# Finer split of the input projection: six parts instead of five, with the modulation-tile schedule, GpSimd operand slots and PSUM use numbers refitted

A Trainium2 kernel in raw Bass, reviewed for correctness before it was run.

## The reference

~~~python
import jax, jax.numpy as jnp
from jax import lax
import numpy as np
D_MODEL = 2048
BATCH = 1
SEQ = 256
DEPTH = 1
CHUNK = 64
Q_BLOCK = 128
MIX_WIDTH = D_MODEL
EPS = 1e-6
MLA_HEADS = 8
MLA_Q_LORA = 512
MLA_KV_LORA = 256
MLA_NOPE = 128
MLA_ROPE = 64
MLA_V = 128
ROPE_BASE = 10000.0
SB_HEADS = 8
SB_DIM = 64
FOX_HEADS = 8
FOX_DIM = 64
IN_SIZES = (MLA_Q_LORA, MLA_KV_LORA, MLA_ROPE, 3 * SB_HEADS * SB_DIM, 3 * FOX_HEADS * FOX_DIM, FOX_HEADS)
IN_WIDTH = MLA_Q_LORA + MLA_KV_LORA + MLA_ROPE + 3 * SB_HEADS * SB_DIM + 3 * FOX_HEADS * FOX_DIM + FOX_HEADS
OUT_SIZES = (MLA_HEADS * MLA_V, SB_HEADS * SB_DIM, FOX_HEADS * FOX_DIM)
D_FF = 4 * D_MODEL
kernel_name = 'hybrid_mla_stickbreak_fox_block'
def rms_norm(x, g):
    xf = x.astype(jnp.float32)
    y = xf * lax.rsqrt(jnp.mean(xf * xf, axis=-1, keepdims=True) + EPS)
    return (y * g.astype(jnp.float32)).astype(x.dtype)
def split_sizes(p, sizes):
    idx, acc = [], 0
    for s in sizes[:-1]:
        acc += s
        idx.append(acc)
    return jnp.split(p, idx, axis=-1)
def rope_tables(seq_len, dim):
    pos = jnp.arange(seq_len, dtype=jnp.float32)
    inv = ROPE_BASE ** (-jnp.arange(0, dim, 2, dtype=jnp.float32) / dim)
    ang = pos[:, None] * inv[None, :]
    return jnp.cos(ang), jnp.sin(ang)
def apply_rope(x, cos, sin):
    x1, x2 = jnp.split(x.astype(jnp.float32), 2, axis=-1)
    return jnp.concatenate([x1 * cos - x2 * sin, x2 * cos + x1 * sin], axis=-1).astype(x.dtype)
def head_rms_norm(o, g):
    B, S, H, d = o.shape
    return rms_norm(o, g.reshape(H, d)).reshape(B, S, H * d)
def mla_attention(q_nope, q_rope, k_nope, k_rope, v):
    S = q_nope.shape[1]
    scale = (MLA_NOPE + MLA_ROPE) ** -0.5
    outs = []
    for i in range(S // Q_BLOCK):
        q0, q1 = i * Q_BLOCK, (i + 1) * Q_BLOCK
        s = (jnp.einsum('bqhd,bkhd->bhqk', q_nope[:, q0:q1], k_nope[:, :q1])
             + jnp.einsum('bqhd,bkd->bhqk', q_rope[:, q0:q1], k_rope[:, :q1])).astype(jnp.float32) * scale
        t_pos = jnp.arange(q0, q1)[:, None]
        s_pos = jnp.arange(q1)[None, :]
        allowed = s_pos < (t_pos // CHUNK + 1) * CHUNK
        p = jax.nn.softmax(jnp.where(allowed, s, -jnp.inf), axis=-1)
        outs.append(jnp.einsum('bhqk,bkhd->bqhd', p.astype(v.dtype), v[:, :q1]))
    return jnp.concatenate(outs, axis=1)
def stick_breaking_attention(q, k, v):
    S, d = q.shape[1], q.shape[3]
    scale = d ** -0.5
    outs = []
    for i in range(S // Q_BLOCK):
        q0, q1 = i * Q_BLOCK, (i + 1) * Q_BLOCK
        z = jnp.einsum('bqhd,bkhd->bhqk', q[:, q0:q1], k[:, :q1]).astype(jnp.float32) * scale
        t_pos = jnp.arange(q0, q1)[:, None]
        s_pos = jnp.arange(q1)[None, :]
        strict = s_pos < t_pos
        log_keep = jnp.where(strict, jax.nn.log_sigmoid(-z), 0.0)
        log_stick = lax.cumsum(log_keep, axis=3, reverse=True) - log_keep
        a = jnp.where(strict, jnp.exp(jax.nn.log_sigmoid(z) + log_stick), 0.0)
        outs.append(jnp.einsum('bhqk,bkhd->bqhd', a.astype(v.dtype), v[:, :q1]))
    return jnp.concatenate(outs, axis=1)
def forgetting_attention(q, k, v, log_f):
    S, d = q.shape[1], q.shape[3]
    scale = d ** -0.5
    F = jnp.swapaxes(jnp.cumsum(log_f, axis=1), 1, 2)
    outs = []
    for i in range(S // Q_BLOCK):
        q0, q1 = i * Q_BLOCK, (i + 1) * Q_BLOCK
        s = jnp.einsum('bqhd,bkhd->bhqk', q[:, q0:q1], k[:, :q1]).astype(jnp.float32) * scale
        s = s + F[:, :, q0:q1, None] - F[:, :, None, :q1]
        t_pos = jnp.arange(q0, q1)[:, None]
        s_pos = jnp.arange(q1)[None, :]
        p = jax.nn.softmax(jnp.where(s_pos <= t_pos, s, -jnp.inf), axis=-1)
        outs.append(jnp.einsum('bhqk,bkhd->bqhd', p.astype(v.dtype), v[:, :q1]))
    return jnp.concatenate(outs, axis=1)
def setup_inputs(seed: int = 0) -> dict:
    key = jax.random.key(seed)
    ks = jax.random.split(key, 20)
    n = jax.random.normal
    f32 = jnp.float32
    L, D = DEPTH, D_MODEL
    return {
        'x': n(ks[0], (BATCH, SEQ, D), f32),
        'c': n(ks[1], (BATCH, D), f32),
        'w_ada': n(ks[2], (L, D, 6 * D), f32) * (0.5 * D ** -0.5),
        'b_ada': n(ks[3], (L, 6 * D), f32) * 0.01,
        'norm_mix': 1.0 + 0.02 * n(ks[4], (L, D), f32),
        'w_in': n(ks[5], (L, D, IN_WIDTH), f32) * D ** -0.5,
        'q_norm': 1.0 + 0.02 * n(ks[6], (L, MLA_Q_LORA), f32),
        'w_uq': n(ks[7], (L, MLA_Q_LORA, MLA_HEADS * (MLA_NOPE + MLA_ROPE)), f32) * MLA_Q_LORA ** -0.5,
        'kv_norm': 1.0 + 0.02 * n(ks[8], (L, MLA_KV_LORA), f32),
        'w_ukv': n(ks[9], (L, MLA_KV_LORA, MLA_HEADS * (MLA_NOPE + MLA_V)), f32) * MLA_KV_LORA ** -0.5,
        'b_forget': 0.1 * n(ks[10], (L, FOX_HEADS), f32),
        'out_norm': 1.0 + 0.02 * n(ks[11], (L, MIX_WIDTH), f32),
        'w_out': n(ks[12], (L, MIX_WIDTH, D), f32) * MIX_WIDTH ** -0.5,
        'norm_ffn': 1.0 + 0.02 * n(ks[13], (L, D), f32),
        'w_ff1': n(ks[14], (L, D, D_FF), f32) * D ** -0.5,
        'w_ff2': n(ks[15], (L, D_FF, D), f32) * D_FF ** -0.5,
        'final_norm': 1.0 + 0.02 * n(ks[16], (D,), f32),
    }
def reference(x, c, w_ada, b_ada, norm_mix, w_in, q_norm, w_uq, kv_norm, w_ukv, b_forget,
              out_norm, w_out, norm_ffn, w_ff1, w_ff2, final_norm):
    B, S, _ = x.shape
    cos, sin = rope_tables(S, MLA_ROPE)
    c_act = jax.nn.silu(c)
    for l in range(DEPTH):
        mod = c_act @ w_ada[l] + b_ada[l]
        sh_a, sc_a, g_a, sh_m, sc_m, g_m = [m[:, None, :] for m in jnp.split(mod, 6, axis=-1)]
        h = rms_norm(x, norm_mix[l]) * (1.0 + sc_a) + sh_a
        p = h @ w_in[l]
        p_cq, p_ckv, p_kr, p_sb, p_fox, p_f = split_sizes(p, IN_SIZES)
        q = (rms_norm(p_cq, q_norm[l]) @ w_uq[l]).reshape(B, S, MLA_HEADS, MLA_NOPE + MLA_ROPE)
        kv = (rms_norm(p_ckv, kv_norm[l]) @ w_ukv[l]).reshape(B, S, MLA_HEADS, MLA_NOPE + MLA_V)
        q_nope = q[..., :MLA_NOPE]
        q_rope = apply_rope(q[..., MLA_NOPE:], cos[None, :, None, :], sin[None, :, None, :])
        k_nope, v_mla = kv[..., :MLA_NOPE], kv[..., MLA_NOPE:]
        k_rope = apply_rope(p_kr, cos[None], sin[None])
        o_mla = mla_attention(q_nope, q_rope, k_nope, k_rope, v_mla)
        q_sb, k_sb, v_sb = [t.reshape(B, S, SB_HEADS, SB_DIM) for t in jnp.split(p_sb, 3, axis=-1)]
        o_sb = stick_breaking_attention(q_sb, k_sb, v_sb)
        q_fx, k_fx, v_fx = [t.reshape(B, S, FOX_HEADS, FOX_DIM) for t in jnp.split(p_fox, 3, axis=-1)]
        log_f = jax.nn.log_sigmoid((p_f + b_forget[l]).astype(jnp.float32))
        o_fx = forgetting_attention(q_fx, k_fx, v_fx, log_f)
        g_mla, g_sb, g_fx = split_sizes(out_norm[l], OUT_SIZES)
        o = jnp.concatenate([head_rms_norm(o_mla, g_mla), head_rms_norm(o_sb, g_sb),
                             head_rms_norm(o_fx, g_fx)], axis=-1)
        x = x + g_a * (o @ w_out[l])
        h = rms_norm(x, norm_ffn[l]) * (1.0 + sc_m) + sh_m
        x = x + g_m * (jnp.square(jax.nn.relu(h @ w_ff1[l])) @ w_ff2[l])
    return rms_norm(x, final_norm)
_drawn_inputs = setup_inputs
def setup_inputs(seed=0):
    import zlib
    import numpy as np
    out = dict(_drawn_inputs(seed))
    spreads = {}
    factors = {'b_ada': 2.997,
     'norm_mix': 8.0,
     'q_norm': 8.0,
     'kv_norm': 8.0,
     'b_forget': 8.0,
     'out_norm': 21.845,
     'norm_ffn': 16.76,
     'final_norm': 24.563}
    for name, (base, spread) in spreads.items():
        noise = np.random.default_rng([zlib.crc32(name.encode()), seed]).standard_normal(out[name].shape)
        drawn = base * np.exp(spread * noise) if base else spread * noise
        out[name] = __import__('jax').numpy.asarray(drawn.astype(out[name].dtype))
    for name, factor in factors.items():
        out[name] = (out[name] * factor).astype(out[name].dtype)
    return out
~~~

## The kernel before

This version passed the check below.

Parts that the change does not touch are left out, as marked.

~~~python
from contextlib import ExitStack
import numpy as np
import concourse.bass as bass
from concourse import mybir
P = 128
D, S, FF = 2048, 256, 8192
EPS = 1e-6
KT = D // P
H, QL, KVL, NOPE, ROPE, VD = 8, 512, 256, 128, 64, 128
DH = 64
CHUNK, ROPE_BASE = 64, 10000.0
MASKED = -1e30
BW = 512
UK = 2
UC = UK * BW
RING = 4
LAG = RING
AHEAD = LAG + RING
U_IN = 8 * (KT // UK)
U_UQ, U_UKV = 3 * (QL // P // UK), 4 * (KVL // P // UK)
U_LAT = U_UQ + U_UKV
LAT_ENDS = [1, 3, 5, 6, 7, 8, 9]
U_OUT = (D // BW) * (KT // UK)
HALF = FF // 2 // P
U_FF1 = (FF // 2 // BW) * (KT // UK)
U_FF2 = (D // BW) * (HALF // UK)
B_LAT = U_IN
B_OUT = B_LAT + U_LAT
B_FF = B_OUT + U_OUT
B_VEC = B_FF + 2
UNITS = B_FF + 2 * (U_FF1 + U_FF2)
ADA = 4
SH_A, SC_A, G_A, SH_M, SC_M, G_M = range(6)
PARTS = (1, 1, 2, 2, 2)
PART_AT = (0, 1, 2, 4, 6, 8)
BLOCKS = 8
V_BLOCKS = (4, 7)
A_GA, A_SHM, A_SCM, A_GM, A_END = 64, 96, 128, 160, 192
A_EARLY = 16
A_X, A_OUT = A_GA + A_EARLY, A_GA + A_EARLY + 48
T_OUT = 100
SHIFT = 1
WIDE, RAWS = 5, 6
A_WIDE = A_GA - A_GA % WIDE
U_WIDE = 48
MIX_POOL = {10: 1, 16: 2, 19: 3}
def ada_of(a):
    if A_GA <= a < A_GM:
        m, half = (a - A_GA, 1) if a < A_X else (a - A_X, 0) if a < A_OUT else (a - A_OUT + A_EARLY, 1)
        return (G_A, SH_M, SC_M)[m // KT], m % KT, half
    pair, side, half = a // 4, a % 2, a % 4 // 2
    if a < A_GA:
        return (SC_A, SH_A)[side], pair, half
    return G_M, pair % 8 * 2 + side, half
def ada_part(a):
    return a - A_GA if a < A_X else a - A_X if a < A_OUT else a - A_OUT + A_EARLY
def ada_slot(a):
    return a % WIDE if a < A_WIDE else (a - A_WIDE) % ADA
def ada_round(a):
    return a // WIDE + 1 if a < A_WIDE else A_WIDE // WIDE + (a - A_WIDE) // ADA + 1
def ada_before(a):
    return a - WIDE if a < A_WIDE + ADA else a - ADA
def raw_slot(u):
    return u % RAWS if u < U_WIDE else u % RING
def raw_before(u):
    return u - RAWS if u < U_WIDE + RING else u - RING
def raw_round(u):
    return u // RAWS + 1 if u < U_WIDE else U_WIDE // RAWS + (u - U_WIDE) // RING + 1
ADA_STOPS = ((8, 9, 10, 12, 14, 16, 17, 18, 19), (19, 21, 23, 25, 27, 30, 32, 32, 32),
             (32, 35, 38, 41, 44, 46, 48, 48, 48), (48, 51, 54, 57, 60, 62, 64, 64, 64),
             (64, 67, 69, 71, 73, 75, 76, 78, 80))
USE_XS = 0
USE_IN = 1
USE_LST = 37
USE_OUT = 42
USE_FFN = 46
USE_FF1A, USE_FF2A, USE_FF1B, USE_FF2B, USE_END = 47, 55, 59, 67, 71
READY_XS, READY_ROT, READY_FFN, READY_END = 1, 2, 3, 4
R_MIX, R_CQ, R_CKV, R_O, R_FFN = 0, 8, 10, 11, 19
C_C, C_B, C_MIX, C_FFN, C_OUT, C_FIN, C_QN, C_KVN, C_BF, C_ONE, C_ID = np.cumsum(
    [0, D // P, 6 * KT, KT, KT, KT, KT, QL // P, KVL // P, 1, P]).tolist()
C_END = C_ID + P
K_ROT, K_COS, K_SIN, K_TRI, K_NEG, K_SEL, K_BF = np.cumsum([0, P, S, S, P, P, H]).tolist()
K_END = K_BF + 4 * P // 2
F32, F32R, BF16 = mybir.dt.float32, mybir.dt.float32r, mybir.dt.bfloat16
ALU, ACT, AX = mybir.AluOpType, mybir.ActivationFunctionType, mybir.AxisListType
SOFT, HEADS = 2 * H, 3 * H
AT_SB, AT_FX, AT_ML = 0, H, 2 * H
LAT_OF = ((0, 1), (2, 3), (4, 5), (6,), (7,), (8,), (9,))
TURN_LAG, WEIGH_LAG = 2, 3
STEPS = H + SOFT + WEIGH_LAG
OUT_BLOCK = (0, 0, 1, 1, 0, 0, 1, 1, 0, 0, 0, 0, 1, 1, 1, 1) + 8 * (2,) + 8 * (3,)
OUT_K = (0, 1, 0, 1, 2, 3, 2, 3, 4, 5, 6, 7, 4, 5, 6, 7) + 2 * tuple(range(8))
OUT_ENDS = (12, 16, 24, 32)
ADA_STICK = (0, 3, 7, 11, 13, 15, 17, 20, 23)
def ada_at(t):
    if t < H:
        return range(A_X + ADA_STICK[t], A_X + ADA_STICK[t + 1])
    at = lambda i: A_X + ADA_STICK[H] + (48 - ADA_STICK[H]) * min(15, i) // 15
    return range(at(t - H), at(t - H + 1))
def ada_out(j):
    at = lambda i: A_OUT + 4 + (A_GM - A_OUT - 4) * min(24, max(0, i - 5)) // 24
    return range(at(j), at(j + 1))
T_CQ, T_CKV, T_KR, T_F = 0, 4, 6, 7
def hybrid_block(nc, xt_in, cols_in, consts_in, w_ada, weights, out):
    ctx = ExitStack()
    with ctx:
        def sb(name, shape, dt=F32, at=ctx):
            return at.enter_context(nc.sbuf_tensor(name, shape, dt))
        def sem(name):
            return ctx.enter_context(nc.semaphore(name))
        raw = sb("raw", [P, RING, UK, BW])
        w_hi = sb("w_hi", [P, RING, UK, BW], F32R)
        w_lo = sb("w_lo", [P, RING, UK, BW], F32R)
        xT = sb("xT", [P, KT, S])
        ada = sb("ada", [P, ADA, D // 2])
        c_rep = sb("c_rep", [P, D])
        tmp = sb("tmp", [P, 4, S])
        tmp2 = sb("tmp2", [P, 4, S])
        cols = sb("cols", [P, C_END])
        mod = sb("mod", [P, 6, KT])
        c_act = sb("c_act", [P, KT])
        gain = sb("gain", [P, KT])
        plus_one = sb("plus_one", [P, 2 * KT])
        half_sum = sb("half_sum", [P, 2])
        part_sum = sb("part_sum", [P, 6 * KT])
        rstd = sb("rstd", [P, 2, S])
        small = sb("small", [P, KT])
        row = sb("row", [P, 2, HEADS])
        hss = sb("hss", [P, 2, HEADS])
        hy = sb("hy", [P, 2, HEADS])
        ht = sb("ht", [P, 2, HEADS])
        mx = sb("mx", [P, SOFT, 2])
        with ExitStack() as r:
            q_nope = sb("q_nope", [P, H, S], F32, r)
            k_nope = sb("k_nope", [P, H, S], F32, r)
            q_rope = sb("q_rope", [P, H // 2, S], F32, r)
            foxA = sb("foxA", [P, S], F32, r)
            foxG = sb("foxG", [P, S], F32, r)
            foxB = sb("foxB", [P, 2, S], F32, r)
            v_mla = sb("v_mla", [P, 2, H * VD], F32, r)
        hT = sb("hT", [P, KT, 2, S], F32R)
        with ExitStack() as r:
            pT = sb("pT", [P, 8, S], F32, r)
            with ExitStack() as v:
                qk = sb("qk", [P, 16, S], F32, v)
            oT = sb("oT", [P, 8, 2, S], F32R, r)
            v_sb = sb("v_sb", [P, 2, BW], F32, r)
            v_fx = sb("v_fx", [P, 2, BW], F32, r)
            consts = sb("consts", [P, K_END + 56], F32, r)
            with ExitStack() as v:
                xn = sb("xn", [P, KT, S], F32, v)
            o_tok = sb("o_tok", [P, 2, D], F32, r)
            with ExitStack() as v:
                lat = sb("lat", [P, 6, 2, S], F32R, v)
            with ExitStack() as v:
                more = sb("more", [P, 3, D // 2], F32, v)
                pt = sb("pt", [P, 2, 3 * P], F32, v)
                el = sb("el", [P, 2, 3 * P], F32, v)
                sp = sb("sp", [P, 2, 3 * P], F32, v)
        act = sb("act", [P, HALF, 2, S], F32R)
        ssq = sb("ssq", [P, 4, S])
        sq = sb("sq", [P, 4, S])
        squares = (tmp, tmp2, sq, qk[:, 0:4, :])
        rope_raw = tmp
        ones = cols[:, C_ONE:C_ONE + P]
        ident = cols[:, C_ID:C_ID + P]
        y0 = el[:, :, 0:S]
        y_lat = pt[:, :, 0:S]
        kv_r, kv_y, kv_t = small[:, 0:2], small[:, 2:4], small[:, 4:6]
        fx, fl = tmp2[0:H, 3, :], tmp2[0:H, 2, :]
        packed = consts[:, K_BF:K_END].bitcast(BF16)
        ident16, mask_sb, mask_fox, mask_mla = (packed[:, n * P:(n + 1) * P] for n in range(4))
        def scratch(t):
            return t[:, :, :].rearrange("p a b -> p (a b)")
        probs = [scratch(tmp)[:, i * 384:i * 384 + 384] for i in range(2)]
        ps = [ctx.enter_context(nc.psum_tensor(f"ps{i}", [P, 4, 512], F32)) for i in range(2)]
        ld_cols, ld_const, ld_out = sem("ld_cols"), sem("ld_const"), sem("ld_out")
        ld_x = [sem(f"ld_x{i}") for i in range(4)]
        raw_full = [sem(f"raw_full{i}") for i in range(max(RING, RAWS))]
        ada_full = [sem(f"ada_full{i}") for i in range(WIDE)]
        hi_done = sem("hi_done")
# ... lines 183 to 226 left out
        def split(use):
            if USE_OUT <= use < USE_FFN:
                return (ps[0][:, 2:4, :], ps[1][:, 0:2, :])[(use - USE_OUT) % 2]
            return ps[use % 2][:, 0:2, :]
        def quarters(banks):
# ... lines 232 to 235 left out
        def in_use(p, b):
            return USE_IN + 8 * p + b + (1 if USE_IN + 8 * p + b >= USE_LST else 0)
        def lo_ready(u):
            return (lo_pool, u + 1) if u < B_VEC else (lo_vec, u - B_VEC + 1)
# ... lines 240 to 249 left out
        def ada_in_part(p, b):
            return range(ADA_STOPS[p][b], ADA_STOPS[p][b + 1])
        def ada_room(a):
            slot = ada_slot(a)
# ... lines 254 to 258 left out
        def load_order():
# ... lines 260 to 262 left out
            due = [(units[max(0, u - RING)] + SHIFT, 0, u) for u in range(B_FF + AHEAD)]
            for p, n in enumerate(PARTS):
                for b in range(BLOCKS):
                    due += [(8 * PART_AT[p] + n * b, 1, a) for a in ada_in_part(p, b)]
            for t in range(STEPS):
                due += [(U_IN + 2 * t if t < H else U_IN + 2 * H + 1.2 * (t - H), 1, a) for a in ada_at(t)]
# ... lines 269 to 288 left out
        def _(sp):
# ... lines 290 to 312 left out
            for j in range(UNITS - B_FF - AHEAD):
                load_unit(B_FF + AHEAD + j)
                if j % 2 == 1 and A_GM + j // 2 + ADA < A_END:
                    load_ada(A_GM + j // 2 + ADA)
            for j in range(4):
# ... lines 318 to 322 left out
        def _(sc):
# ... lines 324 to 351 left out
            def lat_operand(m):
                sc.wait_ge(part_done, 8 * len(PARTS) - 8 + (1 if m < 2 else 2))
                sc.wait_ge(op_lo, R_CQ + m - 1)
                t = tmp[:, 2 * (m % 2):2 * (m % 2) + 2, :]
# ... lines 356 to 394 left out
            u = RING
            for p, n in enumerate(PARTS):
                for b in range(BLOCKS):
                    if p + 1 < len(PARTS):
                        if b == (7 if p else 6):
                            mix_operand(PART_AT[p + 2] - 1)
                        if b == 4 and PARTS[p + 1] == 2:
                            mix_operand(PART_AT[p + 1])
                    for _ in range(n):
                        hi(0, 0, 0, u)
                        u += 1
                    if p == 0:
# ... lines 407 to 409 left out
                        sc.sem_inc(psum_free, 1)
                    elif not p + 1 == len(PARTS):
                        pass
                    elif b == 2:
# ... lines 414 to 567 left out
            for half in range(2):
                base = B_FF + half * (U_FF1 + U_FF2)
                use1 = (USE_FF1A, USE_FF1B)[half]
                for it in range(4):
                    for b in range(2):
# ... lines 573 to 580 left out
                def down(it, last=False):
                    for b in range(2):
                        for j in range(16):
                            if not (last and b == 1 and j >= 16 - LAG):
                                hi(base + U_FF1 + LAG, 32, it, 16 * b + j)
                        if last and b == 1:
                            square_tiles(12, 6)
                        elif half == 1:
# ... lines 589 to 597 left out
        def _(gp):
# ... lines 599 to 629 left out
            for u in range(U_IN + 4):
                if u in MIX_POOL:
                    mix_lo(MIX_POOL[u])
                lo(u)
                if u in (U_IN - 5, U_IN - 3, U_IN - 1):
# ... lines 635 to 687 left out
        def _(ve):
# ... lines 689 to 743 left out
                                 ALU.mult).then_inc(gain_ready, 1)
            def slot_of(n):
                return tmp[:, 2 * (n % 2):2 * (n % 2) + 2, :]
            def scaled_pair(n, src, g, half):
                if n >= 2:
                    ve.wait_ge(op_lo, n - 1)
                for k in range(2):
                    ins = ve.scalar_tensor_tensor(out=slot_of(n)[:, k, :], in0=src[:, k, :], scalar=g[:, k:k + 1],
                                                  in1=rstd[:, half, :], op0=ALU.mult, op1=ALU.mult)
                ins.then_inc(t_ready, 1)
            def operand_lo(n, dst, bias):
                ve.wait_ge(op_hi, n + 1)
                if bias is None:
                    ve.tensor_tensor(dst[:, :, 1, :], slot_of(n), dst[:, :, 0, :].bitcast(F32),
                                     ALU.subtract).then_inc(op_lo, 1)
                else:
                    for k in range(2):
                        ins = ve.scalar_tensor_tensor(out=dst[:, k, 1, :], in0=slot_of(n)[:, k, :],
                                                      scalar=bias[:, k:k + 1], in1=dst[:, k, 0, :].bitcast(F32),
                                                      op0=ALU.add, op1=ALU.subtract)
                    ins.then_inc(op_lo, 1)
            def norm_t(r0, j):
                scaled_pair(r0 + j, xT[:, 2 * j:2 * j + 2, :], gain[:, 2 * j:2 * j + 2], 0)
            def norm_lo(r0, shift, j):
                operand_lo(r0 + j, hT[:, 2 * j:2 * j + 2, :, :], mod[:, shift, 2 * j:2 * j + 2])
            def add_block(p, b):
                use, dst = in_use(p, b), part_dest(b)
                if p == 1 and b == 0:
                    ve.wait_ge(psum_free, USE_IN + 9)
                ve.wait_ge(part_done, 8 if p == 1 else 8 * (p - 1) + b + 1)
                ve.wait_ge(unit_used, 8 * PART_AT[p] + PARTS[p] * (b + 1))
                ve.tensor_tensor(dst, dst, part_psum(b, use), ALU.add).then_inc(part_done, 1)
                ve.wait_ge(part_done, 8 * p + b + 1)
                ve.sem_inc(psum_free, 1)
            def gate_block(use, used, step, blocks, blk, g, it):
                ve.wait_ge(unit_used, used + step * it)
                for n in range(4):
                    x = xT[:, blk + n, :]
                    ins = ve.scalar_tensor_tensor(out=x, in0=set_of(use)[:, n, :], scalar=mod[:, g, blk + n:blk + n + 1],
                                                  in1=x, op0=ALU.mult, op1=ALU.add).then_inc(x_new, 1)
                ve.wait_ge(x_new, 4 * blocks + 4 + 8 * it)
                ve.sem_inc(psum_free, 1)
            ve.sem_inc(psum_free, 1)
            ve.wait_ge(ld_cols, 16)
            for n, g in enumerate((SC_A, SC_M)):
                ve.tensor_scalar(plus_one[:, n * KT:(n + 1) * KT], cols[:, C_B + KT * g:C_B + KT * g + KT], 1.0, None,
                                 ALU.add).then_inc(one_added, 1)
            ve.wait_ge(silu_step, 1)
            den = small[:, 0:KT]
            ve.tensor_scalar(den, c_act[:, :], 1.0, None, ALU.add).then_inc(silu_step, 1)
            ve.wait_ge(silu_step, 2)
            ve.reciprocal(den, den).then_inc(silu_step, 1)
            ve.wait_ge(silu_step, 3)
            ve.tensor_tensor(c_act[:, :], cols[:, C_C:C_C + KT], den, ALU.mult).then_inc(silu_step, 1)
            ve.wait_ge(one_added, 2)
            def mix_gain(j):
                ve.wait_ge(ada_done, 8 * j + 8)
                for k in range(2 * j, 2 * j + 2):
                    ins = ve.tensor_scalar(gain[:, k:k + 1], mod[:, SC_A, k:k + 1],
                                           cols[:, C_MIX + k:C_MIX + k + 1], None, ALU.mult)
                ins.then_inc(gain_ready, 1)
            def mix_lo(j):
                ve.wait_ge(op_hi, j + 1)
                if j - 1 in MIX_POOL.values():
                    ve.wait_ge(op_lo, j)
                ve.tensor_tensor(hT[:, 2 * j:2 * j + 2, 1, :], tmp[:, 2 * (j % 2):2 * (j % 2) + 2, :],
                                 hT[:, 2 * j:2 * j + 2, 0, :].bitcast(F32), ALU.subtract).then_inc(op_lo, 1)
            def latent_means():
                banks = split(USE_LST)
                ve.wait_ge(lat_summed, 3)
                ve.wait_ge(xn_rest, 3)
                ve.tensor_scalar(kv_r, banks[:, 1, S:S + 2], 1.0 / KVL, EPS, ALU.mult, ALU.add)
                for k, n_feat in enumerate((QL, KVL)):
                    ins = ve.tensor_scalar(rstd[:, k, :], banks[:, 0, k * S:(k + 1) * S], 1.0 / n_feat, EPS,
                                           ALU.mult, ALU.add)
                ins.then_inc(mean_done, 1)
                ve.wait_ge(ld_const, 16)
                ve.tensor_tensor(sp[:, 0, 0:S], pT[:, T_KR, :], consts[:, K_COS:K_COS + S], ALU.mult).then_inc(kr_term, 1)
                ve.wait_ge(kr_turned, 1)
                ve.tensor_tensor(sp[:, 1, 0:S], banks[:, 1, 0:S], consts[:, K_SIN:K_SIN + S],
                                 ALU.mult).then_inc(kr_term, 1)
                ve.wait_ge(kr_term, 2)
                ve.sem_inc(psum_free, 1)
                ve.tensor_tensor(pT[:, T_KR, :], sp[:, 0, 0:S], sp[:, 1, 0:S], ALU.add).then_inc(rope_done, 1)
            ve.wait_ge(c_spread, 1)
            for a in range(2):
                ada_tile(a)
            ve.wait_ge(c_spread, 2)
            ada_tile(2)
            ve.wait_ge(psum_ready, READY_XS)
            mean(USE_XS, 0, 0, D).then_inc(mean_done, 1)
            ve.wait_ge(mean_done, 1)
            ve.sem_inc(psum_free, 1)
            for a in range(3, 8):
                ada_tile(a)
            mix_gain(0)
            mix_lo(0)
            ve.wait_ge(rstd_ready, 1)
            for p, n in enumerate(PARTS):
                last = p + 1 == len(PARTS)
                for b in range(BLOCKS):
                    todo = list(ada_in_part(p, b))
                    if not last:
                        if p == 0 and b == 5:
                            mix_gain(1)
                        if p and b == 3:
                            mix_gain(PART_AT[p + 1])
                        if p and b == 6:
                            mix_gain(PART_AT[p + 2] - 1)
                    for a in todo[:1]:
                        ada_tile(a)
                    if p == 2 and b >= 6:
                        h = b - 6
                        ve.tensor_copy(c_rep[:, h * D // 2:(h + 1) * D // 2], crep_ps[h]).then_inc(c_kept, 1)
                    if last and b == 4:
                        latent_means()
                    for a in todo[1:]:
                        ada_tile(a)
                    if not last:
                        if b == 4 and PARTS[p + 1] == 2 and PART_AT[p + 1] not in MIX_POOL.values():
                            mix_lo(PART_AT[p + 1])
                        if b == (7 if p else 6) and PART_AT[p + 2] - 1 not in MIX_POOL.values():
                            mix_lo(PART_AT[p + 2] - 1)
                    if last and b == 2:
                        ve.tensor_scalar(fx, pT[0:H, T_F, :], cols[0:H, C_BF:C_BF + 1], None,
                                         ALU.add).then_inc(forget_step, 1)
                    if p:
                        add_block(p, b)
            invert_latents()
            ve.wait_ge(forget_step, 4)
            ve.scalar_tensor_tensor(out=fx, in0=fx, scalar=0.0, in1=fl, op0=ALU.min,
                                    op1=ALU.subtract).then_inc(forget_step, 1)
            sin4 = consts[:, K_SIN:K_SIN + S].unsqueeze(1).to_broadcast([P, 4, S])
            dests = [q_nope[:, 0:4, :], q_nope[:, 4:8, :], rope_raw[:, :, :], k_nope[:, 0:4, :], k_nope[:, 4:8, :]]
            def read_latent(n):
                ve.wait_ge(unit_used, B_LAT + LAT_OF[n][-1] + 1)
                if n == 2:
                    ve.wait_ge(op_lo, R_CQ + 3)
                r = rstd[:, 0 if n < 3 else 1, :].unsqueeze(1).to_broadcast([P, 4, S])
                if n < 3:
                    ve.scalar_tensor_tensor(out=dests[n], in0=quarters(latents), scalar=(NOPE + ROPE) ** -0.5, in1=r,
                                            op0=ALU.mult, op1=ALU.mult).then_inc(latent_read, 1)
                else:
                    ve.tensor_tensor(dests[n], quarters(latents), r, ALU.mult).then_inc(latent_read, 1)
            def softplus(i):
                ve.wait_ge(ln_done, i + 1)
                if i >= 2:
                    ve.wait_ge(sums_done, i - 1)
                ve.scalar_tensor_tensor(out=sp[:, i % 2, :], in0=z_bank(i)[:, 0:3 * P], scalar=0.0,
                                        in1=el[:, i % 2, :], op0=ALU.max, op1=ALU.add).then_inc(softplus_done, 1)
            def soft_max(j):
                s = score_bank(j)
                ve.wait_ge(scores_done, H + j + 1)
                ve.tensor_reduce(mx[:, j, 0:1], s[:, 0:P], AX.X, ALU.max, negate=True).then_inc(max_done, 1)
                ve.tensor_reduce(mx[:, j, 1:2], s[:, P:3 * P], AX.X, ALU.max, negate=True).then_inc(max_done, 1)
            def read_group(n):
                ready, src, c, heads = ((4, ps[1][:, 3, :], H * VD, 4), (8, ps[1][:, 3, :], H * VD + 4 * DH, 4),
                                        (12, group_bank(0), H * VD + H * DH, 4),
                                        (16, group_bank(1), H * VD + H * DH + 4 * DH, 4),
                                        (18, group_bank(2), 0, 2), (20, group_bank(3), 2 * VD, 2),
                                        (22, group_bank(4), 4 * VD, 2), (24, group_bank(5), 6 * VD, 2))[n]
                ve.wait_ge(out_ready, ready)
                ve.tensor_copy(o_tok[:, :, c:c + 2 * P].rearrange("p q (h d) -> p h q d", h=heads),
                               src.rearrange("p (h q d) -> p h q d", h=heads, q=2))\
                    .then_inc(out_read, 1)
            def sum_outputs(n):
                at, heads = ((AT_SB, 8), (AT_FX, 8), (AT_ML, 4), (AT_ML + 4, 4))[n]
                ve.wait_ge(out_squared, n + 1)
                ve.tensor_reduce(hss[:, :, at:at + heads],
                                 scratch(tmp2).rearrange("p (q h d) -> p q h d", q=2, h=heads), AX.X,
                                 ALU.add).then_inc(out_summed, 1)
            def head_mean(n, at, count, feats):
                h, r, t = hss[:, :, at:at + count], row[:, :, at:at + count], ht[:, :, at:at + count]
                ve.scalar_tensor_tensor(out=t, in0=r, scalar=EPS, in1=r, op0=ALU.mult,
                                        op1=ALU.mult).then_inc(head_step, 1)
                ve.wait_ge(head_step, n)
                return ve.scalar_tensor_tensor(out=h, in0=h, scalar=1.0 / feats, in1=t, op0=ALU.mult, op1=ALU.add)
            def head_newton(n, at, count):
                h, y, t = hss[:, :, at:at + count], hy[:, :, at:at + count], ht[:, :, at:at + count]
                ve.wait_ge(head_ln, (n // 4) * 2 + 2)
                ve.scalar_tensor_tensor(out=t, in0=y, scalar=-0.5, in1=y, op0=ALU.mult,
                                        op1=ALU.mult).then_inc(head_step, 1)
                ve.wait_ge(head_step, n + 1)
                ve.tensor_tensor(t, t, h, ALU.mult).then_inc(head_step, 1)
                ve.wait_ge(head_step, n + 2)
                ve.scalar_tensor_tensor(out=h, in0=t, scalar=1.5, in1=y, op0=ALU.add,
                                        op1=ALU.mult).then_inc(head_scaled, 1)
            def out_lo(pair):
                ve.wait_ge(op_hi, R_O + pair + 1)
                for k in range(2):
                    kt = (2 * pair + k + 8) % KT
                    dst = oT[:, kt - 8, :, :] if pair < 4 else hT[:, kt, :, :]
                    ins = ve.scalar_tensor_tensor(
                        out=dst[:, 1, :], in0=late_bank(pair)[:, k * S:(k + 1) * S],
                        scalar=cols[:, C_OUT + kt:C_OUT + kt + 1], in1=dst[:, 0, :].bitcast(F32),
                        op0=ALU.mult, op1=ALU.subtract)
                ins.then_inc(op_lo, 1)
            for t in range(STEPS):
                todo = list(ada_at(t))
                if t == 6:
                    read_group(0)
                if t == H:
                    ve.wait_ge(psum_ready, READY_ROT)
                    ve.tensor_tensor(tmp2[:, :, :], quarters(latents), sin4, ALU.mult).then_inc(rope_turned, 1)
                if t == 0:
                    read_latent(0)
                if t < H:
                    softplus(t)
                ahead = 2 if len(LAT_OF[min(t, 6)]) > 1 else 1
                for a in todo[:ahead]:
                    ada_tile(a)
                if 1 <= t < 5:
                    read_latent(t)
                for a in todo[ahead:]:
                    ada_tile(a)
                if t == 1:
                    ve.wait_ge(forget_step, 5)
# ... lines 961 to 1003 left out
            def gate_out(b):
                gate_block(USE_OUT + b, B_OUT + OUT_ENDS[b], 0, b, 4 * b, G_A, 0)
            for j in range(U_OUT):
                for a in ada_out(j):
# ... lines 1008 to 1013 left out
            ve.wait_ge(psum_ready, READY_FFN)
            mean(USE_FFN, 1, 0, D).then_inc(mean_done, 1)
            ve.wait_ge(mean_done, 3)
            ve.sem_inc(psum_free, 1)
# ... lines 1018 to 1025 left out
            for half in range(2):
                base = B_FF + half * (U_FF1 + U_FF2)
                use1 = (USE_FF1A, USE_FF1B)[half]
                for it in range(8):
                    for j in range(8):
                        lo(base + LAG + 8 * it + j)
                        if half == 0 and j == 1 and it == 0:
                            ve.wait_ge(c_kept, 2)
                        if half == 0 and j % 2 == 1:
                            ada_tile(A_GM + 4 * it + j // 2)
                    n = 8 * half + it + 1
# ... lines 1037 to 1045 left out
                    ve.tensor_tensor(act[:, 4 * it:4 * it + 4, 1, :], tmp2[:, :, :],
                                     act[:, 4 * it:4 * it + 4, 0, :].bitcast(F32), ALU.subtract).then_inc(act_lo, 1)
                use2 = (USE_FF2A, USE_FF2B)[half]
                if half == 0:
                    ve.wait_ge(ada_done, A_END)
                def down(it, last=False):
                    for b in range(2):
                        for j in range(16):
                            if not (last and b == 1 and j >= 16 - LAG):
                                lo(base + U_FF1 + LAG + 32 * it + 16 * b + j)
                        gate_block(use2 + b + 2 * it, base + U_FF1 + 16 * b + 16, 32, 4 + 4 * half + b,
# ... lines 1057 to 1063 left out
            ve.wait_ge(psum_ready, READY_END)
            mean(USE_END, 0, 0, D).then_inc(mean_done, 1)
            invert(4)
            for k in range(KT):
# ... lines 1068 to 1071 left out
        def _(pe):
# ... lines 1073 to 1075 left out
            def unit(u, banks, rhs, kt0, ready, first, last):
# ... lines 1077 to 1080 left out
                for k in range(UK):
                    for n in range(4):
                        w = w_hi[:, slot, k, n * P:(n + 1) * P]
                        for half in range(2):
                            pe.matmul(acc[:, n, :], w, rhs[:, kt0 + k, half, :],
                                      start=first and k == 0 and n % 2 == 0 and half == 0, stop=False,
                                      skip_group_check=True)
                pe.wait_ge(*lo_ready(u))
                for k in range(UK):
                    for n in range(4):
                        ins = pe.matmul(acc[:, n, :], w_lo[:, slot, k, n * P:(n + 1) * P], rhs[:, kt0 + k, 0, :],
                                        start=False, stop=last and k == UK - 1, skip_group_check=True)
                ins.then_inc(unit_used, 1)
            def turned_unit(u, acc, lhs, kt0, ready, first, last):
# ... lines 1095 to 1097 left out
                for k in range(UK):
                    for t in range(2):
                        for half in range(2):
                            pe.matmul(acc[:, t, :], lhs[:, kt0 + k, half, t * P:(t + 1) * P], w_hi[:, slot, k, :],
                                      start=first and k == 0 and half == 0, stop=False, skip_group_check=True)
                pe.wait_ge(*lo_ready(u))
                for k in range(UK):
                    for t in range(2):
                        ins = pe.matmul(acc[:, t, :], lhs[:, kt0 + k, 0, t * P:(t + 1) * P], w_lo[:, slot, k, :],
                                        start=False, stop=last and k == UK - 1, skip_group_check=True)
                ins.then_inc(unit_used, 1)
            def product(u0, units, use, rhs, kt0, ready, turned=False):
# ... lines 1110 to 1144 left out
            keep_warm(5)
            for p, n in enumerate(PARTS):
                for b in range(BLOCKS):
                    product(8 * PART_AT[p] + n * b, n, in_use(p, b), hT, 2 * PART_AT[p],
                            lambda j: (op_lo, PART_AT[p] + j + 1), turned=b in V_BLOCKS)
                    if p + 1 == len(PARTS) and b == 3:
                        take(USE_LST)
                        banks = split(USE_LST)
                        pe.wait_ge(sq_done, 5)
                        for k in range(4):
# ... lines 1155 to 1170 left out
            def latent(n):
                if n:
                    pe.wait_ge(latent_read, n)
                else:
                    pe.wait_ge(psum_free, USE_OUT)
                units = LAT_OF[n]
                for j, v in enumerate(units):
# ... lines 1178 to 1186 left out
            def stick_scores(i):
# ... lines 1188 to 1191 left out
                if i == 0:
                    pe.wait_ge(q_scaled, 1)
                    pe.wait_ge(psum_free, USE_OUT + 1)
                if i == 2:
                    pe.wait_ge(ada_done, A_X)
# ... lines 1197 to 1220 left out
            def soft_scores(j):
# ... lines 1222 to 1238 left out
                for q in range(2):
                    for m, (lhs, rhs) in enumerate(terms):
                        pe.matmul(s[:, q * P:(2 * q + 1) * P], lhs[:, q * P:(q + 1) * P], rhs[:, 0:(q + 1) * P],
                                  start=q == 0 and m == 0, stop=False, skip_group_check=True)
                    ins = pe.matmul(s[:, 2 * q * P:(2 * q + 1) * P], ident16, mask, start=False, stop=q == 1,
                                    skip_group_check=True)
# ... lines 1245 to 1276 left out
            def out_unit(j):
                b, k = OUT_BLOCK[j], OUT_K[j]
                if k == 0:
                    take(USE_OUT + b)
                if j == 0:
                    pe.wait_ge(ada_done, A_OUT)
                if j == 2:
                    pe.wait_ge(probs_copied, SOFT)
                unit(B_OUT + j, split(USE_OUT + b), oT if k < 4 else hT, 2 * (k % 4), (op_lo, R_O + k + 1),
                     k == 0, k == 7)
            for t in range(STEPS):
# ... lines 1288 to 1311 left out
            for j in range(2, U_OUT):
# ... lines 1313 to 1315 left out
                out_unit(j)
            take(USE_FFN)
            residual_sums(USE_FFN, 1, 3, 9)
            stay_warm(3)
            pe.wait_ge(rstd_ready, 3)
            stay_warm(4)
            for half in range(2):
                base = B_FF + half * (U_FF1 + U_FF2)
                use1, use2 = ((USE_FF1A, USE_FF2A), (USE_FF1B, USE_FF2B))[half]
                for b in range(8):
                    product(base + 8 * b, 8, use1 + b, hT, 0, lambda j: (op_lo, R_FFN + j + 1))
                for b in range(4):
                    product(base + U_FF1 + 16 * b, 16, use2 + b, act, 0, lambda j: (act_lo, 8 * half + j // 2 + 1))
            take(USE_END)
            residual_sums(USE_END, 0, 6, 16)
def feature_columns(v):
    return np.asarray(v).reshape(-1, P).T
# ... lines 1333 to 1355 left out
def kernel(x, c, w_ada, b_ada, norm_mix, w_in, q_norm, w_uq, kv_norm, w_ukv, b_forget,
# ... lines 1357 to 1367 left out
    ukv = w_ukv.reshape(KVL, H, NOPE + VD)
    parts = [w_in[UK * P * at:UK * P * (at + n)] for at, n in zip(PART_AT, PARTS)]
    parts += [
        uq[:, :, :NOPE].reshape(QL, -1), uq[:, :, NOPE:].reshape(QL, -1),
# ... lines 1372 to 1393 left out
    aps = [nc.dram_tensor(f"in_{n}", v.shape, F32, kind="ExternalInput").ap() for n, v in arrays.items()]
    y = nc.dram_tensor("y", (P, KT * S), F32, kind="ExternalOutput").ap()
# ... lines 1396 to 1400 left out
~~~

## The change

The input projection accumulates `w_in` in parts along the contraction. The change cuts the third part, which held two row pairs, into two parts of one pair each, so that the matmuls can start on each normalised operand as soon as it exists. The modulation tiles done by VectorE are spread more evenly over the smaller blocks through a new `ADA_STOPS`. GpSimd takes the low halves of operands 2 and 3 at later units, and all PSUM use numbers after the projection move up by eight.

~~~diff
--- before.py
+++ after.py
@@ -30,10 +30,10 @@
 B_VEC = B_FF + 2
 UNITS = B_FF + 2 * (U_FF1 + U_FF2)
 ADA = 4
 SH_A, SC_A, G_A, SH_M, SC_M, G_M = range(6)
-PARTS = (1, 1, 2, 2, 2)
-PART_AT = (0, 1, 2, 4, 6, 8)
+PARTS = (1, 1, 1, 1, 2, 2)
+PART_AT = (0, 1, 2, 3, 4, 6, 8)
 BLOCKS = 8
 V_BLOCKS = (4, 7)
 A_GA, A_SHM, A_SCM, A_GM, A_END = 64, 96, 128, 160, 192
 A_EARLY = 16
@@ -42,9 +42,9 @@
 SHIFT = 1
 WIDE, RAWS = 5, 6
 A_WIDE = A_GA - A_GA % WIDE
 U_WIDE = 48
-MIX_POOL = {10: 1, 16: 2, 19: 3}
+MIX_POOL = {10: 1, 19: 2, 27: 3}
 def ada_of(a):
     if A_GA <= a < A_GM:
         m, half = (a - A_GA, 1) if a < A_X else (a - A_X, 0) if a < A_OUT else (a - A_OUT + A_EARLY, 1)
         return (G_A, SH_M, SC_M)[m // KT], m % KT, half
@@ -65,17 +65,17 @@
 def raw_before(u):
     return u - RAWS if u < U_WIDE + RING else u - RING
 def raw_round(u):
     return u // RAWS + 1 if u < U_WIDE else U_WIDE // RAWS + (u - U_WIDE) // RING + 1
-ADA_STOPS = ((8, 9, 10, 12, 14, 16, 17, 18, 19), (19, 21, 23, 25, 27, 30, 32, 32, 32),
-             (32, 35, 38, 41, 44, 46, 48, 48, 48), (48, 51, 54, 57, 60, 62, 64, 64, 64),
+ADA_STOPS = ((8, 9, 10, 12, 14, 16, 17, 18, 19), (19, 20, 21, 22, 23, 24, 25, 26, 27),
+             (27, 28, 29, 30, 31, 32, 33, 34, 35), (35, 37, 39, 40, 42, 44, 46, 48, 48), (48, 51, 54, 57, 60, 62, 64, 64, 64),
              (64, 67, 69, 71, 73, 75, 76, 78, 80))
 USE_XS = 0
 USE_IN = 1
-USE_LST = 37
-USE_OUT = 42
-USE_FFN = 46
-USE_FF1A, USE_FF2A, USE_FF1B, USE_FF2B, USE_END = 47, 55, 59, 67, 71
+USE_LST = 45
+USE_OUT = 50
+USE_FFN = 54
+USE_FF1A, USE_FF2A, USE_FF1B, USE_FF2B, USE_END = 55, 63, 67, 75, 79
 READY_XS, READY_ROT, READY_FFN, READY_END = 1, 2, 3, 4
 R_MIX, R_CQ, R_CKV, R_O, R_FFN = 0, 8, 10, 11, 19
 C_C, C_B, C_MIX, C_FFN, C_OUT, C_FIN, C_QN, C_KVN, C_BF, C_ONE, C_ID = np.cumsum(
     [0, D // P, 6 * KT, KT, KT, KT, KT, QL // P, KVL // P, 1, P]).tolist()
@@ -845,15 +845,15 @@
                     todo = list(ada_in_part(p, b))
                     if not last:
                         if p == 0 and b == 5:
                             mix_gain(1)
-                        if p and b == 3:
+                        if PARTS[p + 1] == 2 and b == 3:
                             mix_gain(PART_AT[p + 1])
                         if p and b == 6:
                             mix_gain(PART_AT[p + 2] - 1)
                     for a in todo[:1]:
                         ada_tile(a)
-                    if p == 2 and b >= 6:
+                    if p == 3 and b >= 6:
                         h = b - 6
                         ve.tensor_copy(c_rep[:, h * D // 2:(h + 1) * D // 2], crep_ps[h]).then_inc(c_kept, 1)
                     if last and b == 4:
                         latent_means()
~~~

## The check

The check is the build for the chip, then a run in the instruction-level simulator with its race detector on. The run must end, and the outputs must be finite and agree with the reference within bounds. The ways it can end:

A. it passes
B. a data race: two accesses to the same memory (SBUF, PSUM or DRAM) that nothing orders, a PSUM bank conflict among them
C. a semaphore race: a wait that different increments can meet, or an increment or clear that is not ordered with a wait and can change what the wait sees
D. deadlock or hang: instructions wait on each other for ever, whether the build finds the cycle, the simulator stops, or the run times out
E. NaN or inf turns up in an output or on the way
F. wrong values: finite, but they differ from the reference by more than the check allows
G. a read of memory that was never written or still holds another tile's data, or an access out of bounds
H. the build refuses the kernel: no space, an operand or instruction that the hardware rules do not allow, or a check of the builder such as low-precision accumulation
I. the chip stops the program with an error

## The review, before the run

**PSUM use numbers.** Six parts of eight blocks give 48 uses plus the latent-statistics use. `in_use(5, 3)` is 44, `USE_LST` is 45, and `in_use(5, 4)` to `in_use(5, 7)` are 46 to 49. `USE_OUT` is 50, and the later ones follow: 54, 55, 63, 67, 75, 79. Every shift is eight, so the parity that picks `ps[use % 2]` is kept. Safe.

**Unit counts.** The sum 1+1+1+1+2+2 is still 8 pairs, so `U_IN` = 64. The wait `8 * PART_AT[p] + PARTS[p] * (b + 1)` gives 8, 16, 24, 32, 48 and 64 at the part ends. `add_block` waits on the previous part's `part_done` and returns `psum_free` once per block. `lat_operand` uses `len(PARTS)`. Safe as far as shown.

**Operand order.** ScalarE makes operand 1 at p=0, 2 at p=1 b=7, 3 at p=2 b=7, 4 and 5 in p=3, and 6 and 7 in p=4. Operand 2 comes before `hi` of unit 4+8+7 = 19, and operand 3 before unit 27. These match `MIX_POOL = {10: 1, 19: 2, 27: 3}`, where GpSimd runs `mix_lo` just before `lo(u)`. VectorE takes 4 to 7, and `if j - 1 in MIX_POOL.values()` orders 4 after 3. Safe.

**`c_rep` copy.** It moves from p=2 to p=3. In both versions that is the part ending at unit 32. Safe.

**`ada_done` against `mix_gain`.** `mix_gain(j)` starts with `ve.wait_ge(ada_done, 8 * j + 8)`. The tiles that raise this count are issued by `ada_tile` on VectorE itself, in program order. The other waits (`A_X`, `A_OUT`, `A_END`) fit one count per tile. The call stands before `for a in todo[:1]: ada_tile(a)`, so at block b only tiles below `ADA_STOPS[p][b]` have been issued. Each call must therefore satisfy `ADA_STOPS[p][b] >= 8 * j + 8`:

- p=0 b=5, j=1: needs 16, has 16.
- p=1 b=6, j=2: needs 24, has 25.
- p=2 b=6, j=3: needs 32, has 33.
- p=3 b=3, j=4: needs 40, has 40.
- p=3 b=6, j=`PART_AT[5] - 1` = 5: needs 48. The row is `(35, 37, 39, 40, 42, 44, 46, 48, 48)`, so index 6 is **46**.
- p=4 b=3, j=6: needs 56, has 57.
- p=4 b=6, j=7: needs 64, has 64.

The fifth line fails. VectorE waits for 48 with 46 tiles issued, and tiles 46 and 47 are this block's own `todo`, behind the wait in the same queue. The need is real: `gain` columns 10 and 11 read `mod[:, SC_A, 10:12]`, and `ada_of` maps pair 11 to tiles 44 to 47. The old row for the same call was `(32, 35, 38, 41, 44, 46, 48, ...)`, which has 48 at index 6.

No other visible code can supply the missing counts. Every tile from 0 to 191 goes through VectorE's `ada_tile`. The rest then stalls: `add_block(3, 6)` never runs, ScalarE gets no gain for operand 5, `psum_free` stops, and TensorE stops in `take`.

**Other failures first.** The blocks before p=3 b=6 keep the old ordering: `part_done` chain, `psum_free`, `op_hi`/`op_lo`. No unordered access shows up there. `load_order` computes its due times from `PARTS` and `ADA_STOPS`; the elided part was not checked. Shapes, dtypes and numerics do not change, apart from one more fp32 partial sum.

**Least trust:** the fourth row of `ADA_STOPS`, index 6, against `mix_gain(PART_AT[p + 2] - 1)`.

Chances: A 3%, B 2%, C 1%, D 92%, E 0.3%, F 1%, G 0.4%, H 0.2%, I 0.1%.

Forecast: D

## The result

The version deadlocked.

~~~text
DeadlockException: Deadlock detected!
simulate(): machine quiescent with 19 timeline(s) still parked — deadlock:
  core 0 I-1351: parked on SemWait { wait: SyncWait { sync_type: semaphore, id: 133, ant_name: Some("gain_ready"), wait_mode: sem_ge_imm, wait_value: Some(6), wait_reg: None }, receive_overhead_ns: 4 }
  core 0 I-226: parked on SemWait { wait: SyncWait { sync_type: semaphore, id: 124, ant_name: Some("ada_done"), wait_mode: sem_ge_imm, wait_value: Some(47), wait_reg: None }, receive_overhead_ns: 0 }
  core 0 I-2898: parked on SemWait { wait: SyncWait { sync_type: semaphore, id: 118, ant_name: Some("hi_done"), wait_mode: sem_ge_imm, wait_value: Some(36), wait_reg: None }, receive_overhead_ns: 35 }
  core 0 I-2900: parked on DeviceAcquire { device: Engine { engine: Pool, component: WAIT_STAGE }, role: OTHER, parts: DeviceParts { mask: 65535, mode: 0 } }
  core 0 I-2902: parked on DeviceAcquire { device: Engine { engine: Pool, component: WAIT_STAGE }, role: OTHER, parts: DeviceParts { mask: 65535, mode: 0 } }
  core 0 I-2904: parked on DeviceAcquire { device: Engine { engine: Pool, component: WAIT_STAGE }, role: OTHER, parts: DeviceParts { mask: 65535, mode: 0 } }
  core 0 I-2906: parked on DeviceAcquire { device: Engine { engine: Pool, component: WAIT_STAGE }, role: OTHER, parts: DeviceParts { mask: 65535, mode: 0 } }
  core 0 I-2908: parked on DeviceAcquire { device: Engine { engine: Pool, component: WAIT_STAGE }, role: OTHER, parts: DeviceParts { mask: 65535, mode: 0 } }
  core 0 I-2910: parked on DeviceAcquire { device: Engine { engine: Pool, component: WAIT_STAGE }, role: OTHER, parts: DeviceParts { mask: 65535, mode: 0 } }
  core 0 I-2912: parked on DeviceAcquire { device: Engine { engine: Pool, component: WAIT_STAGE }, role: OTHER, parts: DeviceParts { mask: 65535, mode: 0 } }
  core 0 I-2914: parked on DeviceAcquire { device: Engine { engine: Pool, component: WAIT_STAGE }, role: OTHER, parts: DeviceParts { mask: 65535, mode: 0 } }
  core 0 I-2922: parked on DeviceAcquire { device: Engine { engine: Pool, component: ISSUE_QUEUE }, role: OTHER, parts: DeviceParts { mask: 65535, mode: 0 } }
  core 0 I-3388: parked on SemWait { wait: SyncWait { sync_type: semaphore, id: 124, ant_name: Some("ada_done"), wait_mode: sem_ge_imm, wait_value: Some(48), wait_reg: None }, receive_overhead_ns: 7 }
  core 0 I-3389: parked on DeviceAcquire { device: Engine { engine: DVE, component: WAIT_STAGE }, role: OTHER, parts: DeviceParts { mask: 65535, mode: 0 } }
  core 0 I-3391: parked on De
~~~

## The repair

A later version passed the same check. Against the failing version:

~~~diff
--- before.py
+++ after.py
@@ -61,19 +61,19 @@
 def ada_before(a):
     return a - WIDE if a < A_WIDE + ADA else a - ADA
 def raw_slot(u):
     return u % RAWS if u < U_WIDE else u % RING
 def raw_before(u):
     return u - RAWS if u < U_WIDE + RING else u - RING
 def raw_round(u):
     return u // RAWS + 1 if u < U_WIDE else U_WIDE // RAWS + (u - U_WIDE) // RING + 1
 ADA_STOPS = ((8, 9, 10, 12, 14, 16, 17, 18, 19), (19, 20, 21, 22, 23, 24, 25, 26, 27),
-             (27, 28, 29, 30, 31, 32, 33, 34, 35), (35, 37, 39, 40, 42, 44, 46, 48, 48), (48, 51, 54, 57, 60, 62, 64, 64, 64),
+             (27, 28, 29, 30, 31, 32, 33, 34, 35), (35, 37, 39, 40, 43, 46, 48, 48, 48), (48, 51, 54, 57, 60, 62, 64, 64, 64),
              (64, 67, 69, 71, 73, 75, 76, 78, 80))
 USE_XS = 0
 USE_IN = 1
 USE_LST = 45
 USE_OUT = 50
 USE_FFN = 54
 USE_FF1A, USE_FF2A, USE_FF1B, USE_FF2B, USE_END = 55, 63, 67, 75, 79
 READY_XS, READY_ROT, READY_FFN, READY_END = 1, 2, 3, 4
 R_MIX, R_CQ, R_CKV, R_O, R_FFN = 0, 8, 10, 11, 19
~~~

## Why

**The fault.** It lies in the fourth row of `ADA_STOPS`, `(35, 37, 39, 40, 42, 44, 46, 48, 48)`, read against `mix_gain`. That helper begins with `ve.wait_ge(ada_done, 8 * j + 8)`. At p=3, b=6 the line `mix_gain(PART_AT[p + 2] - 1)` gives `PART_AT[5] - 1` = 5, so the wait is for 48.

**Code order on VectorE.** Before that trip the engine has issued tiles 0 to 7 in the opening loops, then every tile below index 6 of the row. That is 46 tiles, 0 to 45. Within the trip, `mix_gain(5)` comes first. `for a in todo[:1]: ada_tile(a)` and `for a in todo[1:]` come after it and hold tiles 46 and 47, the range from index 6 to index 7.

The waiter therefore stands ahead of its holders in the same queue. VectorE waits for 48, and the two increments still missing belong to instructions it will not reach. It waits on itself, and no other engine can release it.

**The tool's lines.** I-3388 is parked on `ada_done` with `wait_value: Some(48)`, and I-3389 stands behind it on `engine: DVE`. The other entries follow from this stall:

- I-1351 waits for `gain_ready` at 6. Calls `mix_gain(0)` to `mix_gain(4)` give five; the sixth is the one that is stuck. This fits ScalarE's `mix_operand(5)`, at p=3, b=7.
- I-2898 waits for `hi_done` at 36. ScalarE's counter `u` is 4 + 24 + 7 = 35 at p=3, b=7, and `hi` of unit 35 comes after `mix_operand(5)`. The Pool entries behind I-2898 are its queue.
- I-226 waits for `ada_done` at 47. `ada_before(51)` is 46, so this fits the load of tile 51 waiting for tile 46 to be consumed. It also shows that the count had not passed 46.

**Where the change let it in.** The old split made the same call at p=2, b=6, with the row `(32, 35, 38, 41, 44, 46, 48, 48, 48)`. Index 6 there is 48, so all 48 tiles stood ahead of the wait. The refitted row spreads its tiles more evenly and moved the last two past the call that needs them.

**The repair.** It changes that one row to `(35, 37, 39, 40, 43, 46, 48, 48, 48)`. Index 6 is now 48, so tiles 46 and 47 fall in block 5, ahead of `mix_gain(5)`. Index 3 stays 40, which still meets `mix_gain(4)` at b=3.

This cures the order. The wait is untouched and the tiles it needs now come first; no check was weakened. Only index 6 is needed for the cure. The new values at indices 4 and 5 spread the moved work over blocks 3 to 5. By the same count `(35, 37, 39, 40, 42, 44, 48, 48, 48)` would also clear the wait (not run).

The rest of the change has no part in the failure: the new `PARTS`, the `MIX_POOL` units, the use numbers raised by eight, the two changed conditions. The repair leaves all of it alone and the check passes.

**Not settled.** The tool's list is cut off, so TensorE's stopping point is not shown. It prints no engine for the `SemWait` entries. The body of `ada_tile` is in lines left out too, so that it raises `ada_done` on VectorE, once per tile, is read from its callers and from waits that fit. The helpers that issue the waits of I-1351, I-2898 and I-226 are in lines left out, so tying those three to operand 5, unit 35 and tile 51 is arithmetic that fits.

## On a chip

It would very likely hang a chip as well: the Trainium skill's TensorE page says VectorE's queue is strict FIFO, so the tiles behind the wait could not overtake it. The skill's "Debugging Trainium Hangs" lists unsatisfiable semaphore waits as a usual cause of kernel hangs, which end in an execute timeout. No run on a chip is shown.

## The review in hindsight

The review was right in both letter and place. The deciding step was to write out every `mix_gain` call in the loop over the parts as `ADA_STOPS[p][b] >= 8 * j + 8`, with the actual row values. The six other calls in that list hold with a slack of one or none, and the call at p=3, b=6 needs 48 against 46.

It then closed the two ways out. It noted that tiles 46 and 47 are the block's own `todo`, placed after the wait, and that pair 11's modulation comes from tiles 44 to 47. By `ada_of`, tile 46 is half of the `SC_A` column that `mix_gain(5)` reads (tile 47 belongs to `SH_A`), so the wait is not merely too strict. It also compared the old row, which has 48 at index 6.

Its account of the aftermath, that ScalarE gets no gain for operand 5, fits the tool's wait on `gain_ready` at 6. No real flaw shows.

## What to carry to other kernels

When a schedule table is refitted to a new loop split, list every wait whose count depends on the table and compare it with the work issued ahead of it in code order, at the exact trip and position of the wait. If an engine waits for a semaphore count that only its own later instructions can complete, it stops for ever, even when the totals over the whole loop agree. Check each row at the index where the wait stands: here the row still ended at 48, yet held only 46 where 48 was needed.
